# A change to a kernel

A Trainium2 kernel in raw Bass. Each change is traced through the code before it is run; then its result is given, and at the end why.

## The inputs

From the reference program:

~~~python
D_MODEL = 2048
BATCH = 1
SEQ = 256
DEPTH = 2
N_MIXERS = 2
N_GLA_LAYERS = (DEPTH + 1) // 2
N_FOX_LAYERS = DEPTH // 2
GLA_HEADS = 4
GLA_KEY_DIM = D_MODEL // 2
GLA_VAL_DIM = D_MODEL
GLA_HEAD_K = GLA_KEY_DIM // GLA_HEADS
GLA_HEAD_V = GLA_VAL_DIM // GLA_HEADS
GLA_GATE_RANK = 16
GLA_GATE_TEMP = 16.0
GLA_CHUNK = 64
GLA_IN = 2 * GLA_KEY_DIM + 2 * GLA_VAL_DIM + GLA_GATE_RANK
FOX_HEAD_DIM = 128
FOX_HEADS = D_MODEL // FOX_HEAD_DIM
FOX_BLOCK = 128
FOX_IN = 4 * D_MODEL + FOX_HEADS
D_FF = ((8 * D_MODEL + 2) // 3 + 255) // 256 * 256
RMS_EPS = 1e-6
kernel_name = "hybrid_gla_fox_interleaved"
_drawn_inputs = setup_inputs
def setup_inputs(seed: int = 0) -> dict:
    key = jax.random.key(seed)
    ks = jax.random.split(key, 17)
    f32 = jnp.float32
    def nrm(k, shape, scale):
        return jax.random.normal(k, shape, f32) * scale
    D = D_MODEL
    return {
        "x": nrm(ks[0], (BATCH, SEQ, D), 1.0),
        "norm_mix": 1.0 + nrm(ks[1], (DEPTH, D), 0.02),
        "norm_ffn": 1.0 + nrm(ks[2], (DEPTH, D), 0.02),
        "gla_w_in": nrm(ks[3], (N_GLA_LAYERS, D, GLA_IN), D ** -0.5),
        "gla_w_g2": nrm(ks[4], (N_GLA_LAYERS, GLA_GATE_RANK, GLA_KEY_DIM), GLA_GATE_RANK ** -0.5),
        "gla_b_g2": nrm(ks[5], (N_GLA_LAYERS, GLA_KEY_DIM), 0.02),
        "gla_o_gain": 1.0 + nrm(ks[6], (N_GLA_LAYERS, GLA_HEAD_V), 0.02),
        "gla_w_o": nrm(ks[7], (N_GLA_LAYERS, GLA_VAL_DIM, D), GLA_VAL_DIM ** -0.5),
        "fox_w_in": nrm(ks[8], (N_FOX_LAYERS, D, FOX_IN), D ** -0.5),
        "fox_b_f": 1.0 + nrm(ks[9], (N_FOX_LAYERS, FOX_HEADS), 0.1),
        "fox_q_gain": 1.0 + nrm(ks[10], (N_FOX_LAYERS, FOX_HEAD_DIM), 0.02),
        "fox_k_gain": 1.0 + nrm(ks[11], (N_FOX_LAYERS, FOX_HEAD_DIM), 0.02),
        "fox_w_o": nrm(ks[12], (N_FOX_LAYERS, D, D), D ** -0.5),
        "ffn_w_gate": nrm(ks[13], (DEPTH, D, D_FF), D ** -0.5),
        "ffn_w_up": nrm(ks[14], (DEPTH, D, D_FF), D ** -0.5),
        "ffn_w_down": nrm(ks[15], (DEPTH, D_FF, D), D_FF ** -0.5),
    }
def setup_inputs(seed=0):
    import zlib
    import numpy as np
    out = dict(_drawn_inputs(seed))
    spreads = {}
    factors = {'norm_ffn': 3.019,
     'gla_b_g2': 8.0,
     'gla_o_gain': 4.389,
     'fox_b_f': 36.2,
     'fox_q_gain': 32.992,
     'fox_k_gain': 34.592}
    for name, (base, spread) in spreads.items():
        noise = np.random.default_rng([zlib.crc32(name.encode()), seed]).standard_normal(out[name].shape)
        drawn = base * np.exp(spread * noise) if base else spread * noise
        out[name] = __import__('jax').numpy.asarray(drawn.astype(out[name].dtype))
    for name, factor in factors.items():
        out[name] = (out[name] * factor).astype(out[name].dtype)
    return out
~~~

## The kernel

This version passes the check below. Parts that the changes do not touch are left out, as marked.

~~~python
from contextlib import ExitStack
import numpy as np
import concourse.bass as bass
from concourse import mybir
F32 = mybir.dt.float32
F32R = mybir.dt.float32r
U32 = mybir.dt.uint32
ALU = mybir.AluOpType
ACT = mybir.ActivationFunctionType
AX = mybir.AxisListType
P = 128
Q = 32
SLOTS = 4
KC_CHUNK = 2
N = 512
TB = 2
# ... lines 17 to 19 left out
class Lin:
# ... lines 21 to 30 left out
    def v(self):
        return self.base if self.reg is None else self.reg * self.per + self.base
# ... lines 33 to 39 stand in the diff
    CH = KC // KC_CHUNK
    DFF = w_gate.shape[2]
# ... lines 42 to 49 stand in the diff
    FPH = GF // GH
    HD = P
    FH = D // HD
    QT = KD // N
    assert S == TB * P and HV == N and HD == P and R == FH == 16
    C = {}
    c = 0
    for name, chunks in (("gla_in", (2 * QT + 2 * DT) * CH), ("gla_o", DT * CH), ("ffn0", 2 * FT * CH),
                         ("down0", DT * HCH), ("fox_in", 4 * DT * CH), ("fox_o", DT * CH),
                         ("ffn1", 2 * FT * CH), ("down1", DT * HCH)):
        C[name] = c
# ... lines 61 to 107 left out
    with ctx:
        def sb(name, shape, dt=F32):
            return ctx.enter_context(nc.sbuf_tensor(name, shape, dt))
        def sem(name):
            return ctx.enter_context(nc.semaphore(name))
# ... lines 113 to 115 left out
        sb("pad", [P, (-(-(-nc.sbuf_base // 32) * 32)) % ALIGN // 4])
# ... lines 117 to 123 left out
        xt_hi = sb("xt_hi", [P, KC, S], F32R)
        xt_lo = sb("xt_lo", [P, KC, S], F32R)
# ... lines 126 to 133 left out
        gcol = sb("gcol", [P, 84])
        b_f = sb("b_f", [FH, 1])
# ... lines 136 to 151 left out
        def at(name, shape, offset, dt=F32):
# ... lines 153 to 155 left out
        K = 1024
# ... lines 157 to 161 left out
        x_raw = at("x_turned_raw", [P, KC, S], 32 * K)
# ... lines 163 to 172 left out
        NW = Q + R
        NCOLS = KC * NW + P - NW
        wn = at("gla_wn", [P, NCOLS], 54 * K)
# ... lines 176 to 179 left out
        w_g2 = at("gla_w_g2", [2 * Q + R, KD], 78 * K)
        w_g2s = at("gla_w_g2_split", [2 * Q + R, KD], 86 * K, F32R)
        nrS = at("gla_narrow_split", [2 * Q + R, S], 90 * K, F32R)
        nrT = at("gla_narrow_T", [R, S], 91 * K)
        narrow_low = at("narrow_low", [R, S], 84 * K)
        ac = at("gla_ac", [P, GH, P], 86 * K)
# ... lines 186 to 191 left out
        fwn = at("fox_wn", [P, NCOLS], 64 * K)
# ... lines 193 to 198 left out
        def over(name, shape, address, dt=F32):
# ... lines 200 to 220 left out
        c_dram = nc.dram_tensor("minus_c", [FH, S], F32, kind="Internal").ap()
        acc = ctx.enter_context(nc.psum_tensor("acc", [P, 2, TB, N], F32))
        tp = ctx.enter_context(nc.psum_tensor("tp", [P, 4, S], F32))
        wk = ctx.enter_context(nc.psum_tensor("wk", [P, 2, N], F32))
        wk4 = wk[:, :, :].rearrange("p b (f t) -> p (b f) t", t=S)
        landed = [sem(f"chunk_landed_{s}") for s in range(SLOTS)]
# ... lines 227 to 239 stand in the diff
        gate_done = sem("gate_done")
        out_stored = sem("out_stored")
# ... lines 242 to 248 stand in the diff
        e_done, u_done, l_done, la_done, b_done = (sem("exp_done"), sem("u_done"), sem("ln_done"),
                                                   sem("log_gate_done"), sem("running_sum_done"))
# ... lines 251 to 274 left out
        GAIN_MIX0, GAIN_MIX1, GAIN_FFN0, GAIN_FFN1, GAIN_O, BIAS_G, GAIN_QK = 0, 16, 32, 48, 64, 68, 76
        @block.sync
        def _(sp):
            def load(src, row, col, c, j, kept=0):
                slot = j % SLOTS
                wait(sp, lo_done, c + (j - SLOTS + 1 + kept))
                sp.dma_start(
                    raw[:, slot, :].rearrange("p (k n) -> p k n", n=N),
                    src[row:row + KC_CHUNK * P, bass.ds(col, N) if not isinstance(col, int) else slice(col, col + N)]
                    .rearrange("(k p) n -> p k n", p=P)).then_inc(landed[slot], 16)
# ... lines 285 to 289 left out
            def swiglu(layer, c_up, c_down):
# ... lines 291 to 296 left out
                for i in range(DT // 2):
                    for n, (kind, t, j) in enumerate(ORDER[layer][i]):
                        load(w_down[layer], j * KC_CHUNK * P, i * (2 * N) + t * N, Lin(c_down + 2 * HCH * i), n,
                             int(n >= SLOTS and ORDER[layer][i][n - SLOTS][:2] == ("seven", 0)))
            def load_half(h):
                s = slice(h * KC_CHUNK, (h + 1) * KC_CHUNK)
                sp.dma_start(x_raw[:, s, :], x_turned[:, s, :]).then_inc(half_landed[h], 16)
            def load_x(t):
# ... lines 305 to 311 stand in the diff
                    load_half(h)
                for t in x_before.get(j, ()):
                    load_x(t)
                load(gla_w_in[0], j % CH * KC_CHUNK * P, j // CH * N, Lin(C["gla_in"]), j)
            project(gla_w_in[0], 2 * N, 2 * QT + 2 * DT - 2, C["gla_in"] + 2 * CH)
            project(gla_w_o[0], 0, DT, C["gla_o"])
            swiglu(0, C["ffn0"], C["down0"])
            project(fox_w_in[0], 0, 3 * DT, C["fox_in"])
# ... lines 320 to 327 left out
        def _(pe):
# ... lines 329 to 337 left out
            def tile(pair, c, off, hi, lo, chunks=CH, turn_n=None, mid=None, before=None, ready=None,
                     rows_first=False, second=ident, first=None):
                for j in range(chunks):
# ... lines 341 to 345 left out
                    if j == 4:
                        if turn_n is not None:
                            turn(turn_n, second)
                        if mid is not None:
                            mid()
                    if j == 6 and turn_n is not None:
# ... lines 352 to 359 stand in the diff
                    if rows_first and j == chunks - 1:
                        order = [(r, b) for b in range(TB) for r in range(KC_CHUNK)]
                    for r, b in order:
                        k = j * KC_CHUNK + r
                        wh = w_hi[:, slot, r * N:(r + 1) * N]
                        wl = w_lo[:, slot, r * N:(r + 1) * N]
                        o = acc[:, pair, b, :]
                        xh, xl = hi[:, k, b * P:(b + 1) * P], lo[:, k, b * P:(b + 1) * P]
# ... lines 368 to 372 left out
                    last.then_inc(chunk_used, 1)
# ... lines 374 to 377 left out
            def seven_products(c, n, j, step, first, last, ends, layer):
# ... lines 379 to 383 left out
                pe.wait_ge(lo_done, c + n + 1)
# ... lines 385 to 390 left out
                three(acc[:, 0, 0, :], ht_hi[:, k + 1, block0], ht_lo[:, k + 1, block0], w_hi[:, a, lower],
                      w_lo[:, a, lower], False, ends).then_inc(chunk_used, 1)
                pe.wait_ge(lo_done, c + n + 2)
                three(acc[:, 1, 0, :], s_hi[i][:, jj, 3, :], s_lo[i][:, jj, 3, :], w_hi[:, b, lower],
                      w_lo[:, b, lower], first, False).then_inc(chunk_used, 1)
# ... lines 396 to 405 left out
            def gate_up(layer, c_up, i):
# ... lines 407 to 410 left out
                for n, (kind, t, j) in enumerate(ORDER_GU):
                    a = (c.base + n) % SLOTS
                    if kind == "seven" and t == 0:
# ... lines 414 to 416 left out
                        wait(pe, lo_done, c + (n + 1))
# ... lines 418 to 421 left out
                        three(acc[:, 0, 0, :], xt_hi[:, k + 1, block0], xt_lo[:, k + 1, block0], w_hi[:, a, lower],
                              w_lo[:, a, lower], False, last).then_inc(chunk_used, 1)
                        wait(pe, lo_done, c + (n + 2))
# ... lines 425 to 428 left out
                        three(acc[:, 1, 0, :], s_high[:, 3, :], s_low[:, 3, :], w_hi[:, b, lower],
                              w_lo[:, b, lower], first, False).then_inc(chunk_used, 1)
# ... lines 431 to 437 left out
                    elif kind == "one":
                        wait(pe, lo_done, c + (n + 1))
# ... lines 440 to 446 left out
                        last.then_inc(chunk_used, 1)
            def down(c, layer, ready):
                for pp in range(DT // 2):
                    c0 = c + pp * 2 * HCH
                    for n, (kind, t, j) in enumerate(ORDER[layer][pp]):
# ... lines 452 to 459 left out
                        slot = (c0 + n) % SLOTS
                        pe.wait_ge(lo_done, c0 + n + 1)
# ... lines 462 to 474 left out
                        last.then_inc(chunk_used, 1)
            def narrow_product(hl, which):
                pe.wait_ge(narrow_lo, which + 1)
# ... lines 478 to 482 left out
            def rstd_row(which):
                pe.wait_ge(diag_made, which + 1)
# ... lines 485 to 489 left out
            def out_and_ffn(c_o, g_o, c_up, g_up, c_down, g_down, second):
# ... lines 491 to 501 left out
                down(c_down, int(g_down is None), g_up + FT)
# ... lines 503 to 505 left out
            pe.wait_ge(ident_made, 1)
# ... lines 507 to 528 stand in the diff
                pe.matmul(wk[:, 1, 0:TB], flip[:, :], rstd[:, 0, :], start=True, stop=True).then_inc(rstd_flipped, 1)
            levels = ["diag", "far"] + list(LEVELS)
            def z_product(half):
                pe.wait_ge(nr_split, 3)
                pe.wait_ge(g2_lo, 1)
# ... lines 534 to 578 left out
            jobs[slots[first + 2]] = lambda: (turn(Lin(gy), flip), o_product(2))
            jobs[slots[first + 3]] = lambda: (turn(Lin(gy + 1), flip), o_product(3))
# ... lines 581 to 587 stand in the diff
                if (t, 2) in jobs:
                    jobs[t, 2]()
            out_and_ffn(C["gla_o"], G["gla_o"], C["ffn0"], G["ffn0"], C["down0"], G["down0"], flip)
            tile(0, Lin(C["fox_in"]), 0, xt_hi, xt_lo, turn_n=Lin(G["down0"] + DT - 1))
            tile(1, Lin(C["fox_in"]), CH, xt_hi, xt_lo)
            narrow_product(fwn_hl, 1)
            tile(0, Lin(C["fox_in"]), 2 * CH, xt_hi, xt_lo, mid=lambda: rstd_row(1))
            tile(1, Lin(C["fox_in"]), 3 * CH, xt_hi, xt_lo)
            with pe.Fori(2, DT) as i:
                for t in range(2):
                    tile(t, Lin(C["fox_in"], 2 * CH, i), t * CH, xt_hi, xt_lo)
# ... lines 599 to 621 left out
            def pv(g):
                pe.wait_ge(pT_done, 4 * g + 4)
                pe.wait_ge(fv_done, DT)
                if g == 0:
                    pe.wait_ge(max_done, FH)
# ... lines 627 to 643 left out
            jobs[slots[first + 9]] = lambda: (pe.wait_ge(pT_done, FH), turn(Lin(fy)), pv(1))
# ... lines 645 to 652 left out
        def _(ac):
# ... lines 654 to 658 left out
            def hi(c, j):
                slot = (c.base + j) % SLOTS
                cj = c + j
                wait(ac, landed[slot], cj.rounds() * 16 + 16)
                wait(ac, chunk_used, cj + (1 - SLOTS))
                nc.scalar.activation(w_hi[:, slot, :], raw[:, slot, :], ACT.Copy).then_inc(hi_done, 1)
# ... lines 665 to 701 left out
            def down(c, layer, events):
                for pp in range(DT // 2):
                    c0 = c + pp * 2 * HCH
                    for n, (kind, t, j) in enumerate(ORDER[layer][pp]):
                        if (kind, t) == ("seven", 1):
                            slot = (c0 + n) % SLOTS
                            ac.wait_ge(landed[slot], (c0 + n) // SLOTS * 16 + 16)
                            ac.wait_ge(chunk_used, c0 + n + 1 - SLOTS)
                            nc.scalar.activation(w_hi[:, slot, N:2 * N], raw[:, slot, N:2 * N],
                                                 ACT.Copy).then_inc(hi_done, 1)
# ... lines 712 to 716 left out
            def gate_up(layer, c_up, i, silu, turn):
                c = gate_chunk(c_up, i)
                for n, (kind, t, j) in enumerate(ORDER_GU):
                    if (kind, t) == ("seven", 1):
                        slot = (c.base + n) % SLOTS
                        wait(ac, landed[slot], (c + n).rounds() * 16 + 16)
                        wait(ac, chunk_used, c + (n + 1 - SLOTS))
                        nc.scalar.activation(w_hi[:, slot, N:2 * N], raw[:, slot, N:2 * N],
                                             ACT.Copy).then_inc(hi_done, 1)
# ... lines 726 to 743 left out
            def squares(n, norm, t):
                src = stage[:, :, :] if n is not None else xres[:, :, t * N:(t + 1) * N]
# ... lines 746 to 762 left out
            def turn_h(layer, n, t):
                wait(ac, moved, (t + (layer * FT + 1)) * 256)
                dst = ht_hi[:, bass.ds(t.v * 4, 4), :] if t.reg is not None else ht_hi[:, 4 * t.base:4 * t.base + 4, :]
# ... lines 766 to 776 left out
            def scaled(dst, pair, used, scale, func, done, free=None):
                wait(ac, chunk_used, used)
# ... lines 779 to 784 left out
            def narrow_split(src, hl, which):
                ac.wait_ge(narrow_landed[which], 16)
                nc.scalar.activation(hl[:, :], src[:, :], ACT.Copy).then_inc(narrow_hi, 1)
            def narrow_read(which):
                ac.wait_ge(narrow_mm, which + 1)
                nc.scalar.activation(narrow[:, :], wk[0:R, 0, 0:S], ACT.Copy)
                nc.scalar.activation(narrow_low[:, :], wk[Q:Q + R, 0, 0:S], ACT.Copy).then_inc(narrow_out, 1)
            def out_and_ffn(c_o, g_o, c_up, g_up, c_down, g_down, norm, first, first_turn, after):
# ... lines 793 to 798 left out
                def silu(i):
                    count = i if isinstance(i, int) else 0
                    reg = i is not None and not isinstance(i, int)
                    wait(ac, chunk_used, Lin(c_up + CH, 2 * CH, i) if reg else Lin(c_up + (2 * count + 1) * CH))
# ... lines 803 to 830 left out
                if not layer:
                    gain = GAIN_MIX1
                    done = DONE[layer]
                    for t, pp, n in ((0, 0, done[0] + 6), (1, 1, 6), (2, 1, done[1] + 6)):
# ... lines 835 to 855 stand in the diff
                    k = KC_CHUNK * h + kk
                    last = nc.scalar.activation(xt_hi[:, k, :], x_raw[:, k, :], ACT.Copy,
                                                scale=gcol[:, GAIN_MIX0 + k:GAIN_MIX0 + k + 1])
                last.then_inc(half_hi, 1)
            ac.wait_ge(gains_landed, 16)
            c0 = Lin(C["gla_in"])
# ... lines 862 to 870 left out
            def stage_qk(t):
                ac.wait_ge(chunk_used, C["gla_in"] + (t + 1) * CH)
                if t:
                    ac.wait_ge(qk_turned, t)
                for b in range(TB):
                    scale = (qrstd if t < QT else grstd)[:, b:b + 1]
# ... lines 877 to 883 stand in the diff
                for f in range(4):
                    ff = 4 * half + f
                    last = nc.scalar.activation(absz[:, ff, :], wk4[:, f, :], ACT.Abs,
                                                bias=gcol[:, BIAS_G + ff:BIAS_G + ff + 1])
# ... lines 888 to 934 left out
                if (t, 2) in jobs:
                    jobs[t, 2]()
# ... lines 937 to 945 stand in the diff
                            squares(None, 0, tt)
                else:
                    tile(c0, t * CH, lambda: empty(t - 1), None, jobs.get((t, 1)))
            out_and_ffn(C["gla_o"], G["gla_o"], C["ffn0"], G["ffn0"], C["down0"], G["down0"], 1,
                        lambda: empty(2 * QT + 2 * DT - 1), lambda: turn_y(gy + 3, 3, GAIN_O), 2)
            cf = C["fox_in"]
            def raw_squares(t):
                wait(ac, chunk_used, Lin(cf + (t.base + 1) * CH, t.per * CH, t.reg))
# ... lines 954 to 970 left out
            def scale_k(t):
                ac.wait_ge(fqk_turned, t + 1)
                if t == DT:
                    link(nc.scalar.activation(gqk[:, :], gcol[:, GAIN_QK:GAIN_QK + 1], ACT.Copy,
                                              scale=gcol[:, GAIN_QK + DT:GAIN_QK + DT + 1]))
                s = fqk[:, 4 * t:4 * t + 4, :]
                nc.scalar.activation(s, s, ACT.Copy, scale=gqk[:, 0:1]).then_inc(k_scaled, 1)
            tile(Lin(cf), 0, lambda: squares(G["down0"] + 3, 2, 3),
                 lambda: turn_x(G["down0"] + 3, GAIN_MIX1, 3))
# ... lines 980 to 986 stand in the diff
                link(nc.scalar.activation(fz[:, 1, :], fz[:, 0, :], ACT.Abs))
                link(nc.scalar.activation(fz[:, 2, :], fz[:, 1, :], ACT.Exp, scale=-1.0))
# ... lines 989 to 1007 left out
            def prob_read(h0):
                for h in (h0, h0 + 1):
                    ac.wait_ge(prob_turned, h + 1)
                    src = tp[:, 2 * (h % 2):2 * (h % 2) + 2, :].rearrange("p a t -> p (a t)")
                    nc.scalar.activation(pT[:, h, :], src[:, 0:3 * P], ACT.Copy).then_inc(pT_done, 1)
# ... lines 1013 to 1037 left out
        def _(ve):
# ... lines 1039 to 1043 left out
            def lo(c, j):
                slot = (c.base + j) % SLOTS
                wait(ve, hi_done, c + (j + 1))
                nc.vector.tensor_tensor(w_lo[:, slot, :], raw[:, slot, :], w_hi[:, slot, :].bitcast(F32),
                                        ALU.subtract).then_inc(lo_done, 1)
# ... lines 1049 to 1072 left out
            def add_x(n, m, pair, used, t, saved):
                ve.wait_ge(chunk_used, used)
# ... lines 1075 to 1090 left out
            def swap_h(n, first, count):
# ... lines 1092 to 1095 left out
                src = stage[:, :, :].rearrange("p b (k c) -> p b k c", c=P)
                dst = hraw[:, :, :].rearrange("p k (b t) -> p b k t", t=P)
# ... lines 1098 to 1102 left out
            def squares_h(n):
                wait(ve, staged, n + 1)
                dst = ht_sq.rearrange("p j (k b c) -> p b k j c", b=TB, c=Q)
# ... lines 1106 to 1114 left out
            def sums(layer, i):
                src = hraw[:, :, :].rearrange("p i (j r b c) -> p r b j i c", r=KC_CHUNK, b=TB, c=Q)
                a11, a12, a21, a22 = (src[:, r, b] for b in range(TB) for r in range(KC_CHUNK))
                dst = s_raw[i][:, :, :, :].rearrange("p j d (i c) -> p d j i c", c=Q)
# ... lines 1119 to 1123 left out
                nc.vector.tensor_tensor(dst[:, 3], a12, dst[:, 1], ALU.subtract).then_inc(sum_raw, 1)
            def later_sums(layer, i, c_down):
                s = slice(4 * i, 4 * i + 4)
                ve.wait_ge(chunk_used, c_down)
# ... lines 1128 to 1131 left out
                src = h_pair.rearrange("p (j r) (b t) -> p j r b t", r=KC_CHUNK, t=P)
                a11, a12, a21, a22 = (src[:, :, r, b, :] for b in range(TB) for r in range(KC_CHUNK))
                dst = s_raw[i]
# ... lines 1135 to 1137 left out
                nc.vector.tensor_tensor(dst[:, :, 3, :], a12, dst[:, :, 1, :], ALU.subtract).then_inc(sum_raw, 1)
# ... lines 1139 to 1143 left out
            def x_sums(layer):
                for h, raw_ in enumerate(xs_raw):
# ... lines 1146 to 1149 left out
                    src = hraw[:, 0:size, :].rearrange("p (j r) (b t) -> p j r b t", r=KC_CHUNK, t=P)
# ... lines 1151 to 1165 left out
            def gate_up(layer, c_up, i, hidden, turn, swap):
# ... lines 1167 to 1169 left out
                for n, (kind, t, j) in enumerate(ORDER_GU):
# ... lines 1171 to 1189 left out
                    if (kind, t) == ("seven", 1):
                        wait(ve, hi_done, c + (n + 1))
                        nc.vector.tensor_tensor(w_lo[:, a, N:2 * N], raw[:, a, N:2 * N],
                                                w_hi[:, a, N:2 * N].bitcast(F32), ALU.subtract).then_inc(lo_done, 1)
# ... lines 1194 to 1206 left out
                    if n == 15:
# ... lines 1208 to 1215 left out
                        wait(ve, chunk_used, c + GATE_ENDS)
# ... lines 1217 to 1255 left out
            def down(c, layer, events):
                for pp in range(DT // 2):
                    c0 = c + pp * 2 * HCH
                    for n, (kind, t, j) in enumerate(ORDER[layer][pp]):
# ... lines 1260 to 1263 left out
                        elif (kind, t) == ("seven", 1):
                            slot = (c0 + n) % SLOTS
                            ve.wait_ge(hi_done, c0 + n + 1)
                            nc.vector.tensor_tensor(w_lo[:, slot, N:2 * N], raw[:, slot, N:2 * N],
                                                    w_hi[:, slot, N:2 * N].bitcast(F32),
                                                    ALU.subtract).then_inc(lo_done, 1)
# ... lines 1270 to 1291 left out
            def narrow_split(src, hl, which):
                ve.wait_ge(narrow_hi, which + 1)
# ... lines 1294 to 1296 left out
            def sum_narrow(which):
                ve.wait_ge(narrow_out, which + 1)
                nc.vector.tensor_tensor(narrow[:, :], narrow[:, :], narrow_low[:, :],
                                        ALU.add).then_inc(narrow_sum, 1)
                ve.wait_ge(narrow_sum, which + 1)
            def out_and_ffn(c_o, g_o, c_up, g_up, c_down, g_down, m, norm, first, first_turn, saved):
# ... lines 1303 to 1311 left out
                def hidden(i):
                    wait(ve, chunk_used, Lin(c_up + (i.base + 1) * 2 * CH, i.per * 2 * CH, i.reg))
# ... lines 1314 to 1332 left out
                def hidden_joined(i):
                    end = gate_chunk(c_up, i)
                    wait(ve, chunk_used, end)
# ... lines 1336 to 1379 left out
                    swapped(g_down + t, pp, (5, 6, 7, 8) if t % 2 else range(n + 1, n + 5))
                    events[spot(pp, n + 9)] = lambda t=t: turn_x(g_down + t, GAIN_MIX1, t, hraw)
# ... lines 1382 to 1389 stand in the diff
                        out=xt_lo[:, k, :], in0=x_raw[:, k, :],
                        scalar=gcol[:, GAIN_MIX0 + k:GAIN_MIX0 + k + 1], in1=xt_hi[:, k, :].bitcast(F32),
                        op0=ALU.mult, op1=ALU.subtract)
                last.then_inc(half_lo, 1)
            def swap_qk(t, first, count):
# ... lines 1395 to 1397 left out
                src = stage[:, :, :].rearrange("p b (k c) -> p b k c", c=P)
                dst = (qT if t < QT else kT)[:, f:f + 4, :].rearrange("p k (b t) -> p b k t", t=P)
# ... lines 1400 to 1406 left out
            def rstd_diagonal(norm):
# ... lines 1408 to 1411 left out
                for b in range(TB):
                    scale = grstd[:, b:b + 1] if norm == 0 else rstd[:, norm, b:b + 1]
                    last = nc.vector.tensor_scalar(diag[:, b, :], ident[:, :], scale, None, ALU.mult)
                last.then_inc(diag_made, 1)
            def narrow_T_read():
                sum_narrow(0)
# ... lines 1418 to 1424 stand in the diff
                nc.vector.tensor_tensor(nrS[2 * Q:2 * Q + R, :], nrT[:, :], nrS[0:R, :].bitcast(F32),
                                        ALU.subtract).then_inc(nr_split, 1)
                ve.wait_ge(g2_hi, 1)
                s = slice(Q, Q + R)
                nc.vector.tensor_tensor(w_g2s[s, :], w_g2[s, :], w_g2s[s, :].bitcast(F32), ALU.subtract).then_inc(g2_lo, 1)
# ... lines 1430 to 1481 left out
            def keep(m):
# ... lines 1483 to 1486 left out
                if m:
                    src = wk[:, 0, :].rearrange("p (h t) -> p h t", h=GH)
# ... lines 1489 to 1497 left out
                for b in range(TB):
                    dst = a0[:, :, 0:P] if b == 0 else a1[:, :, :]
# ... lines 1500 to 1528 left out
            def after(t):
                if (t, 2) in jobs:
# ... lines 1531 to 1536 stand in the diff
                    narrow_split(wn, wn_hl, 0)
# ... lines 1538 to 1540 left out
            out_and_ffn(C["gla_o"], G["gla_o"], C["ffn0"], G["ffn0"], C["down0"], G["down0"], 4, 1,
                        lambda: after(2 * QT + 2 * DT - 1), lambda: turn_y(gy + 3, 3, GAIN_O), 0)
            cf = C["fox_in"]
            def swap_heads(t, first):
                if first == 0:
                    ve.wait_ge(fqk_staged, t + 1)
                src = stage[:, :, :].rearrange("p b (k c) -> p b k c", c=P)
                dst = fqk[:, 4 * t:4 * t + 4, :].rearrange("p k (b t) -> p b k t", t=P)
# ... lines 1549 to 1562 left out
            def fz_read():
# ... lines 1564 to 1566 left out
                nc.vector.tensor_scalar(fz[:, 0, :], fz[:, 1, :], b_f[:, 0:1], None, ALU.add).then_inc(narrow_T, 1)
# ... lines 1568 to 1598 left out
            def reciprocals():
                ve.wait_ge(prob_done, FH)
# ... lines 1601 to 1631 left out
            def last_x(t, used):
                ve.wait_ge(chunk_used, used)
# ... lines 1634 to 1642 left out
            for b in range(TB):
# ... lines 1644 to 1646 left out
                else:
                    ve.wait_ge(chunk_used, C["down1"] + DT * HCH)
# ... lines 1649 to 1651 left out
        def _(po):
            chain = [0]
            def link(ins):
                ins.then_inc(pool_chain, 1)
                chain[0] += 1
                po.wait_ge(pool_chain, chain[0])
            def rsqrt(out_, v, size, tmp, done):
# ... lines 1659 to 1664 left out
                nc.gpsimd.tensor_tensor(out_, y, t, ALU.mult).then_inc(done, 1)
            def x_rstd(norm):
                po.wait_ge(squared, DT * (norm + 1))
# ... lines 1668 to 1671 left out
            def move(layer, t):
                n = G[f"ffn{layer}"] + t
                po.wait_ge(turned, n + 1)
                po.wait_ge(tp_hi, n)
                po.wait_ge(tp_lo, n)
                if t == 0:
                    po.wait_ge(x_sum_raw, layer + 1)
                elif t <= EARLY:
                    po.wait_ge(sum_raw, layer * SETS[0] + t)
                for i in range(4):
                    for j in range(4):
                        po.dma_start(hraw[Q * j:Q * j + Q, i, :], ht_sq[Q * i:Q * i + Q, j, :]).then_inc(moved, 16)
            def save(n, t):
                po.wait_ge(staged, n + 1)
                nc.gpsimd.tensor_copy(xres[:, :, t * N:(t + 1) * N], stage[:, :, :]).then_inc(x_saved, 1)
            link(nc.gpsimd.memset(ident[:, :], 0.0))
            nc.gpsimd.affine_select(out=ident[:, :], in_=ident[:, :], compare_op=ALU.not_equal, fill=1.0, base=0,
                                    pattern=[[-1, P]], channel_multiplier=1).then_inc(ident_made, 1)
# ... lines 1690 to 1698 stand in the diff
            for m, w in enumerate(LEVELS[:-1]):
                v = masks[:, m, :].rearrange("p (g w) -> p g w", w=w)
# ... lines 1701 to 1712 left out
            po.wait_ge(b_done, 1)
            nc.gpsimd.tensor_tensor(dec[:, :, 0:P], bT[:, :, P - 1:P].to_broadcast([P, GF, P]), bT[:, :, 0:P],
                                    ALU.subtract).then_inc(d_done, 1)
            for m, h in enumerate(LEVELS):
                po.wait_ge(fac_done, m + 1)
# ... lines 1718 to 1725 left out
            for h in range(GH):
                po.wait_ge(o_out, h + 1)
# ... lines 1728 to 1730 left out
            x_rstd(1)
            for t in range(FT):
# ... lines 1733 to 1740 stand in the diff
                                    pattern=[[-1, P]], channel_multiplier=1).then_inc(neg_made, 1)
            def head_scales(t):
                po.wait_ge(head_sum, t + 1)
                rsqrt(hrstd[:, :], hsum[:, :], HD, [psc[:, k, :] for k in range(3)], pool_chain)
                chain[0] += 1
                po.wait_ge(pool_chain, chain[0])
                nc.gpsimd.tensor_tensor(hscale[:, :].rearrange("p (b h) -> p b h", h=4),
                                        hrstd[:, :].rearrange("p (b h) -> p b h", h=4),
                                        rstd[:, 2, :].unsqueeze(2).to_broadcast([P, TB, 4]),
                                        ALU.mult).then_inc(head_rstd, 1)
# ... lines 1751 to 1756 left out
            po.wait_ge(narrow_T, 2)
            po.wait_ge(l_done, 2)
# ... lines 1759 to 1763 left out
            po.wait_ge(c_ready, 1)
            po.dma_start(c_dram, fz[:, 1, :]).then_inc(c_stored, 16)
            for g in range(DT):
                head_scales(4 + g)
                if g == 0:
                    po.wait_ge(c_stored, 16)
                spread_bias(g)
            po.wait_ge(bias_landed, 16 * DT)
            last_half = bias[:, :, P:S]
            nc.gpsimd.affine_select(out=last_half, in_=last_half, compare_op=ALU.is_ge, fill=NEG, base=0,
                                    pattern=[[0, FH], [-1, P]], channel_multiplier=1).then_inc(bias_ready, 1)
# ... lines 1775 to 1779 left out
            for t in range(DT - 1):
                po.wait_ge(staged, G["ffn1"] + FT + t + 1)
# ... lines 1782 to 1789 stand in the diff
    from concourse import mybir as _mybir
    from concourse.bass_utils import run_bass_kernel_spmd as _run
# ... lines 1792 to 1794 left out
    laid = dict(inputs)
    x = _np.asarray(inputs["x"])[0]
    turned = _np.concatenate([x[:P], x[P:][::-1]]).T
    laid["x_turned"] = turned.reshape(-1, P, x.shape[0]).transpose(1, 0, 2)
# ... lines 1799 to 1804 stand in the diff
        args.append(nc.dram_tensor(f"in_{name}_dram", a.shape, _mybir.dt.from_np(a.dtype), kind="ExternalInput").ap())
    args.append(nc.dram_tensor("out_0_dram", inputs["x"].shape, _mybir.dt.float32, kind="ExternalOutput").ap())
    build(nc, *args)
    r = _run(nc, [arrays], core_ids=[0])
    return r.results[0]["out_0_dram"]
~~~

## The check

Each version is built for the chip and then run in the instruction-level simulator with its race detector on. The run must end, and the outputs must be finite and agree with the reference within bounds. A version can fail by a data race, a semaphore race, a deadlock, NaN or inf, wrong values, a read of memory that it has not written, or a refusal by the build. The simulator fills memory that was never written with NaN and refuses most reads of bytes that still belong to an earlier tile.

## Change 1, to the kernel above

~~~diff
--- before.py
+++ after.py
@@ -33,7 +33,8 @@
 def wait(eng, sem, count):
     if count.reg is not None or count.base > 0:
         eng.wait_ge(sem, count.v)
-def build(nc, x, x_turned, gains, gla_w_in, gla_w_g2, gla_w_o, fox_w_in, fox_b_f, fox_w_o, w_gate, w_up, w_down, out):
+def build(nc, x, x_turned, gains, gla_narrow, fox_narrow, gla_w_g2, fox_b_f, gla_w_in, gla_w_o, fox_w_in, fox_w_o, w_gate, w_up,
+          w_down, out):
     S, D = x.shape[1], x.shape[2]
     KC = D // P
     DT = D // N
@@ -42,8 +43,8 @@
     FT = DFF // N
     HC = DFF // P
     HCH = HC // KC_CHUNK
-    R = gla_w_g2.shape[1]
-    KD = gla_w_g2.shape[2]
+    R = P // 8
+    KD = gla_w_g2.shape[1]
     GF = KD // P
     HV = N
     GH = D // HV
@@ -227,13 +228,12 @@
         hi_done, lo_done, chunk_used = sem("hi_done"), sem("lo_done"), sem("chunk_used")
         x_landed = [sem(f"x_landed_{t}") for t in range(DT)]
         half_landed = [sem(f"x_turned_half_landed_{h}") for h in range(CH)]
-        half_hi, half_lo = sem("x_half_hi"), sem("x_half_lo")
+        first_half_hi, half_hi, half_lo = sem("x_first_half_hi"), sem("x_half_hi"), sem("x_half_lo")
         rows_summed, last_stored = sem("last_rows_summed"), sem("last_rows_stored")
         gains_landed, small_landed = sem("gains_landed"), sem("small_landed")
         narrow_landed = [sem("gla_narrow_landed"), sem("fox_narrow_landed")]
         flip_made, rstd_flipped, grstd_ready = sem("flip_made"), sem("rstd_flipped"), sem("gla_rstd_ready")
         ident_made, masks_made, consts_made = sem("ident_made"), sem("masks_made"), sem("consts_made")
-        pad_made = sem("narrow_pad_made")
         staged, turned, tp_hi, tp_lo = sem("staged"), sem("turned"), sem("tp_hi_read"), sem("tp_lo_read")
         squared, x_saved, rstd_ready = sem("squared"), sem("x_saved"), sem("rstd_ready")
         pool_chain, dve_chain, act_chain = sem("pool_chain"), sem("dve_chain"), sem("act_chain")
@@ -242,7 +242,7 @@
         narrow_hi, narrow_lo, narrow_mm, narrow_out = (sem("narrow_hi"), sem("narrow_lo"), sem("narrow_mm"),
                                                        sem("narrow_out"))
         narrow_sum, nr_split = sem("narrow_summed"), sem("narrow_T_split")
-        g2_zero, g2_hi, g2_lo = sem("w_g2_pad_made"), sem("w_g2_high"), sem("w_g2_low")
+        split_zero, g2_hi, g2_lo = sem("narrow_split_zeroed"), sem("w_g2_high"), sem("w_g2_low")
         row_done, narrow_T = sem("rstd_row_done"), sem("narrow_T_ready")
         diag_made = sem("rstd_diagonal_made")
         z_mm, z_abs, z_min = sem("z_product"), sem("z_abs"), sem("z_min")
@@ -305,7 +305,7 @@
                 s = slice(t * N, (t + 1) * N)
                 sp.dma_start(xres[:, :, s], x[0, :, s].rearrange("(b p) n -> p b n", p=P)) \
                     .then_inc(x_landed[t], 16)
-            half_before = {0: (0,), 1: (1,), 2: (2,), 3: (3,), 4: (4,), 5: (5,6,7)}
+            half_before = {1: (1,), 2: (2,), 3: (3,), 4: (4,), 5: (5, 6, 7)}
             x_before = {5: (0,), 6: (1,), 7: (2,), 8: (3,)}
             for j in range(2 * CH):
                 for h in half_before.get(j, ()):
@@ -352,8 +352,8 @@
                         wait(pe, tp_hi, turn_n + 1)
                         wait(pe, tp_lo, turn_n + 1)
                     slot = (c.base + off + j) % SLOTS
-                    if first is not None and j == 0:
-                        first(slot)
+                    if first is not None and j < 2:
+                        first(j, slot)
                         continue
                     wait(pe, lo_done, c + (off + j + 1))
                     order = [(r, b) for r in range(KC_CHUNK) for b in range(TB)]
@@ -507,22 +507,27 @@
             warm_up(20)
             pe.wait_ge(flip_made, 1)
             def first_halves(j):
-                if j:
-                    pe.wait_ge(half_hi, j + 1)
+                if j > 1:
+                    pe.wait_ge(half_hi, j)
                     pe.wait_ge(half_lo, j + 1)
-            def first_chunk(slot):
+            def first_chunks(j, slot):
                 blocks = [(r, b) for r in range(KC_CHUNK) for b in range(TB)]
                 wh, wl = ([w[:, slot, r * N:(r + 1) * N] for r in range(KC_CHUNK)] for w in (w_hi, w_lo))
-                pe.wait_ge(half_hi, 1)
-                pe.wait_ge(hi_done, C["gla_in"] + 1)
+                xh, xl = ([[t[:, KC_CHUNK * j + r, b * P:(b + 1) * P] for b in range(TB)] for r in range(KC_CHUNK)]
+                          for t in (xt_hi, xt_lo))
+                if j:
+                    pe.wait_ge(half_hi, j)
+                else:
+                    pe.wait_ge(first_half_hi, 1)
+                pe.wait_ge(hi_done, C["gla_in"] + j + 1)
                 for r, b in blocks:
-                    pe.matmul(acc[:, 0, b, :], xt_hi[:, r, b * P:(b + 1) * P], wh[r], start=(r == 0), stop=False)
-                pe.wait_ge(half_lo, 1)
+                    pe.matmul(acc[:, 0, b, :], xh[r][b], wh[r], start=(j == 0 and r == 0), stop=False)
+                pe.wait_ge(half_lo, j + 1)
                 for r, b in blocks:
-                    pe.matmul(acc[:, 0, b, :], xt_lo[:, r, b * P:(b + 1) * P], wh[r], start=False, stop=False)
-                pe.wait_ge(lo_done, C["gla_in"] + 1)
+                    pe.matmul(acc[:, 0, b, :], xl[r][b], wh[r], start=False, stop=False)
+                pe.wait_ge(lo_done, C["gla_in"] + j + 1)
                 for r, b in blocks:
-                    last = pe.matmul(acc[:, 0, b, :], xt_hi[:, r, b * P:(b + 1) * P], wl[r], start=False, stop=False)
+                    last = pe.matmul(acc[:, 0, b, :], xh[r][b], wl[r], start=False, stop=False)
                 last.then_inc(chunk_used, 1)
             def flip_rstd():
                 pe.wait_ge(rstd_ready, 1)
@@ -581,7 +586,7 @@
             jobs[slots[first + 4]] = lambda: turn(Lin(gy + 2), flip)
             for t in range(2 * QT + 2 * DT):
                 tile(t % 2, Lin(C["gla_in"]), t * CH, xt_hi, xt_lo, mid=jobs.get((t, 1)),
-                     before=first_halves if t == 0 else None, first=first_chunk if t == 0 else None)
+                     before=first_halves if t == 0 else None, first=first_chunks if t == 0 else None)
                 if t == 0:
                     narrow_product(wn_hl, 0)
                     flip_rstd()
@@ -835,21 +840,17 @@
                         events[spot(pp, n)] = lambda t=t: squares(g_down + t, after, t)
                         events[spot(pp, n + 6)] = lambda t=t: turn_x(g_down + t, GAIN_MIX1, t, hraw)
                 down(c_down, layer, events)
-            def load_narrow(dst, src, which):
-                ac.wait_ge(pad_made, 1 + which)
-                ac.dma_start(dst[:, 0:KC * NW].rearrange("p (k r) -> p k r", r=NW)[:, :, 0:R],
-                             src.rearrange("(k p) r -> p k r", p=P)).then_inc(narrow_landed[which], 16)
+            def load_half(h):
+                s = slice(h * KC_CHUNK, (h + 1) * KC_CHUNK)
+                ac.dma_start(x_raw[:, s, :], x_turned[:, s, :]).then_inc(half_landed[h], 16)
             ac.dma_start(gcol[:, :], gains).then_inc(gains_landed, 16)
+            load_half(0)
             ac.wait_ge(consts_made, 1)
             link(nc.scalar.activation(act[:, 0, 0:2], nhalf[:, 0:2], ACT.Copy))
-            def small_loads(j):
-                if j == 2:
-                    load_narrow(wn, gla_w_in[0][:, 2 * KD + 2 * D:2 * KD + 2 * D + R], 0)
-                elif j == 3:
-                    ac.wait_ge(g2_zero, 1)
-                    for q in range(3):
-                        ac.dma_start(w_g2[q * Q:q * Q + R, :], gla_w_g2[0]).then_inc(small_landed, 16)
-                    ac.dma_start(b_f[:, :], fox_b_f.rearrange("a h -> h a")).then_inc(small_landed, 16)
+            def small_loads():
+                ac.dma_start(wn[:, :], gla_narrow).then_inc(narrow_landed[0], 16)
+                ac.dma_start(w_g2[:, :], gla_w_g2).then_inc(small_landed, 16)
+                ac.dma_start(b_f[:, :], fox_b_f).then_inc(small_landed, 16)
             def half_x(h):
                 ac.wait_ge(half_landed[h], 16)
                 for kk in range(KC_CHUNK):
@@ -877,7 +878,7 @@
                     last = nc.scalar.activation(stage[:, b, :], acc[:, t % 2, b, :], ACT.Copy, scale=scale)
                 last.then_inc(qk_staged, 1)
             def gate_weights():
-                ac.wait_ge(small_landed, 64)
+                ac.wait_ge(small_landed, 32)
                 nc.scalar.activation(w_g2s[:, :], w_g2[:, :], ACT.Copy).then_inc(g2_hi, 1)
             def z_read(half):
                 ac.wait_ge(z_mm, half + 1)
@@ -937,9 +938,11 @@
             for t in range(2 * QT + 2 * DT):
                 if t == 0:
                     for j in range(CH):
-                        half_x(j)
+                        if j:
+                            half_x(j)
                         hi(c0, j)
-                        small_loads(j)
+                        if j == 2:
+                            small_loads()
                         if j == CH - 1:
                             narrow_split(wn, wn_hl, 0)
                         for tt in {6: (0,), 7: (1, 2, 3)}.get(j, ()):
@@ -980,7 +983,7 @@
             ac.wait_ge(rstd_ready, 3)
             ac.wait_ge(x_saved, 2 * DT)
             ac.wait_ge(chunk_used, C["fox_in"])
-            load_narrow(fwn, fox_w_in[0][:, 3 * D:3 * D + FH], 1)
+            ac.dma_start(fwn[:, :], fox_narrow).then_inc(narrow_landed[1], 16)
             ac.wait_ge(turned, G["down0"] + DT)
             def forget():
                 ac.wait_ge(narrow_T, 2)
@@ -1382,8 +1385,17 @@
                 down(c_down, layer, events)
             ve.wait_ge(gains_landed, 16)
             c0 = Lin(C["gla_in"])
+            def first_high():
+                ve.wait_ge(half_landed[0], 16)
+                for k in range(KC_CHUNK):
+                    last = nc.vector.tensor_scalar(xt_hi[:, k, :], x_raw[:, k, :],
+                                                   gcol[:, GAIN_MIX0 + k:GAIN_MIX0 + k + 1], None, ALU.mult)
+                last.then_inc(first_half_hi, 1)
             def half_x(h):
-                ve.wait_ge(half_hi, h + 1)
+                if h:
+                    ve.wait_ge(half_hi, h)
+                else:
+                    ve.wait_ge(first_half_hi, 1)
                 for kk in range(KC_CHUNK):
                     k = KC_CHUNK * h + kk
                     last = nc.vector.scalar_tensor_tensor(
@@ -1418,7 +1430,7 @@
                 ve.wait_ge(row_done, 1)
                 nc.vector.tensor_tensor(nrT[:, :], narrow[:, :], wk[0:R, 1, 0:S], ALU.mult).then_inc(narrow_T, 1)
                 ve.wait_ge(narrow_T, 1)
-                ve.wait_ge(g2_zero, 2)
+                ve.wait_ge(split_zero, 1)
                 for q in range(2):
                     nc.vector.tensor_copy(nrS[q * Q:q * Q + R, :], nrT[:, :]).then_inc(nr_split, 1)
                 ve.wait_ge(nr_split, 2)
@@ -1531,6 +1543,7 @@
                     jobs[t, 2]()
             for t in range(2 * QT + 2 * DT):
                 if t == 0:
+                    first_high()
                     for j in range(CH):
                         half_x(j)
                         lo(c0, j)
@@ -1690,9 +1703,7 @@
             link(nc.gpsimd.memset(flip[:, :], 0.0))
             nc.gpsimd.affine_select(out=flip[:, :], in_=flip[:, :], compare_op=ALU.not_equal, fill=1.0, base=1 - P,
                                     pattern=[[1, P]], channel_multiplier=1).then_inc(flip_made, 1)
-            nc.gpsimd.memset(wn[:, :], 0.0).then_inc(pad_made, 1)
-            nc.gpsimd.memset(w_g2[:, :], 0.0).then_inc(g2_zero, 1)
-            nc.gpsimd.memset(nrS[:, :].bitcast(F32), 0.0).then_inc(g2_zero, 1)
+            nc.gpsimd.memset(nrS[:, :].bitcast(F32), 0.0).then_inc(split_zero, 1)
             link(nc.gpsimd.memset(nhalf[:, :], -0.5))
             nc.gpsimd.memset(ones[:, :], 1.0).then_inc(consts_made, 1)
             x_rstd(0)
@@ -1733,8 +1744,6 @@
                 move(0, t)
             for t in range(DT):
                 save(G["down0"] + t, t)
-            po.wait_ge(chunk_used, C["fox_in"])
-            nc.gpsimd.memset(fwn[:, :], 0.0).then_inc(pad_made, 1)
             x_rstd(2)
             link(nc.gpsimd.memset(masks[:, 0, :], 0.0))
             nc.gpsimd.affine_select(out=masks[:, 0, :], in_=masks[:, 0, :], compare_op=ALU.is_ge, fill=NEG, base=0,
@@ -1782,8 +1791,8 @@
                 po.dma_start(out[0, :, t * N:(t + 1) * N].rearrange("(b p) n -> p b n", p=P), stage[:, :, :]) \
                     .then_inc(out_stored, 16)
             po.wait_ge(out_stored, 16 * (DT - 1))
-_INS = ['x', 'x_turned', 'gains', 'gla_w_in', 'gla_w_g2', 'gla_w_o', 'fox_w_in', 'fox_b_f', 'fox_w_o', 'ffn_w_gate',
-        'ffn_w_up', 'ffn_w_down']
+_INS = ['x', 'x_turned', 'gains', 'gla_narrow', 'fox_narrow', 'gla_w_g2', 'fox_b_f', 'gla_w_in', 'gla_w_o', 'fox_w_in',
+        'fox_w_o', 'ffn_w_gate', 'ffn_w_up', 'ffn_w_down']
 def kernel(**inputs):
     import numpy as _np
     import concourse.bacc as _bacc
@@ -1799,6 +1808,16 @@
     rows = [_np.asarray(inputs[n]).reshape(-1, P) for n in ("norm_mix", "norm_ffn", "gla_o_gain", "gla_b_g2")]
     rows += [_np.asarray(inputs[n]).reshape(1, P) for n in ("fox_q_gain",) * 4 + ("fox_k_gain",) * 4]
     laid["gains"] = _np.concatenate(rows).T
+    d, r = x.shape[1], P // 8
+    kd = _np.asarray(inputs["gla_w_g2"]).shape[2]
+    def padded(w):
+        w = _np.pad(w.reshape(-1, P, r), ((0, 0), (0, 0), (0, Q)))
+        return _np.pad(w.transpose(1, 0, 2).reshape(P, -1), ((0, 0), (0, P - Q - r)))
+    laid["gla_narrow"] = padded(_np.asarray(inputs["gla_w_in"])[0][:, 2 * kd + 2 * d:2 * kd + 2 * d + r])
+    laid["fox_narrow"] = padded(_np.asarray(inputs["fox_w_in"])[0][:, 3 * d:3 * d + r])
+    laid["gla_w_g2"] = _np.pad(_np.stack([_np.asarray(inputs["gla_w_g2"])[0]] * 3),
+                               ((0, 0), (0, Q - r), (0, 0))).reshape(3 * Q, kd)[:2 * Q + r]
+    laid["fox_b_f"] = _np.asarray(inputs["fox_b_f"]).reshape(r, 1)
     for name in _INS:
         a = _np.ascontiguousarray(laid[name])
         arrays[f"in_{name}_dram"] = a
~~~

### Trace

1. Inventory, in diff order.
- `build` gains `gla_narrow` and `fox_narrow` and reorders its arguments. `R` becomes `P // 8`, and `KD` becomes `gla_w_g2.shape[1]`.
- Semaphores: `first_half_hi` and `split_zero` are new; `pad_made` and `g2_zero` go.
- SP: `half_before` loses entry 0.
- PE: `tile` calls `first(j, slot)` for j < 2. `first_halves` waits change, and `first_chunks` replaces `first_chunk`.
- ScalarE: it issues `load_half(0)`, `small_loads` has no pad waits, the `small_landed` wait is 32, `half_x(0)` is skipped, and `fwn` is loaded directly.
- VectorE: `first_high` is new, and `half_x(0)` waits on `first_half_hi`. The `nrS` guard becomes `split_zero` 1.
- Pool: the memsets of `wn`, `w_g2` and `fwn` go, and so does a `chunk_used` wait.
- Host: padded arrays and a new `_INS` order.

2. Do the arguments line up? `_INS` is x, x_turned, gains, gla_narrow, fox_narrow, gla_w_g2, fox_b_f, gla_w_in, gla_w_o, fox_w_in, fox_w_o, gate, up, down, then the output. The signature has the same order. `R` = 16 and `FH` = 16, so the assert holds.

3. Host shapes for the narrow weights. `padded` takes [2048, 16] to (16, 128, 16), pads the last axis by 32 to 48, transposes to (128, 16, 48), flattens to 768, and adds 128 - 32 - 16 = 80, giving 848. `NCOLS = KC * NW + P - NW` = 768 + 128 - 48 = 848. Column 48k + r holds row k*128 + p, which is what the removed rearrange gave. The GLA slice starts at 2*1024 + 2*2048 = 6144, the old `2 * KD + 2 * D`; the fox slice starts at 3*D as before. Every column that the memset zeroed now arrives as zero.

4. `gla_w_g2` on the host: a stack (3, 16, 1024), padded to (3, 32, 1024), reshaped to (96, 1024) and cut to 80 rows. The tile is `[2 * Q + R, KD]` = [80, 1024]. The copies sit at rows 0, 32 and 64, like the three removed DMAs, and shape[1] = 1024 gives the right `KD`. `fox_b_f` (16, 1) matches `b_f` [16, 1].

5. The `small_landed` count. Two DMAs add 16 each, for a total of 32, and `ac.wait_ge(small_landed, 32)` asks for both in full. The DMA page of the Trainium skill warns that a partial count on a shared semaphore proves nothing. Here the full sum of everything ever posted is awaited, so no early satisfaction exists. `b_f` is first needed at the fox phase in `fz_read`, well after the ScalarE wait; VectorE inherits it through `ve.wait_ge(g2_hi, 1)`. Lines 1564 to 1566 are left out.

6. Who writes half 0 of `x_raw`, and who waits? ScalarE issues `load_half(0)` into `half_landed[0]` before any wait, and SP no longer issues it, so the count is 16 from one DMA. `first_high` does `ve.wait_ge(half_landed[0], 16)` and stands after `ve.wait_ge(gains_landed, 16)`, which covers `gcol`. SP loads halves 1 to 7 at j = 1, 2, 3, 4, 5, all different bytes.

7. Is `first_high` a legal instruction with a usable result? It is a `tensor_scalar`, SBUF to SBUF, [128, 256], with a [P, 1] fp32 scalar, the form `rstd_diagonal` uses. The output is F32R. Does VectorE round on such a write, so that the later difference is a true low part? The existing split of `nrT` writes `nrS` with `nc.vector.tensor_copy` and then subtracts `nrS[0:R, :].bitcast(F32)`, so VectorE already makes a high part this way. The low part subtracts whatever was stored, so the pair stays consistent.

8. Same-engine dependence. The VectorE page of the Trainium skill says the drain does not protect a read after a write. `half_x(0)` reads `xt_hi[:, 0:2]`, which `first_high` wrote. It starts with `ve.wait_ge(first_half_hi, 1)`, and the increment rides on the k = 1 instruction. The k = 0 instruction carries none, but VectorE is a strict FIFO, and the existing halves use the same last-only increment across an engine boundary.

9. `half_hi` counts. ScalarE now increments for h = 1 to 7, so half h is done at count h.
- VectorE h = 1 waits 1, h = 4 waits 4, h = 7 waits 7.
- PE chunk 0 waits `first_half_hi` 1 and `half_lo` 1. Chunk 1 waits `half_hi` 1 and `half_lo` 2.
- PE chunks 2 to 7 wait `half_hi` j and `half_lo` j + 1, so chunk 7 asks for 7 and 8, both reached.
- A wait on 8 in an unprinted line would hang; none is printed.

10. PE arithmetic. With j = 0, `start` is true at r = 0 for b = 0 and b = 1, each its own 2 KiB bank of `acc[:, 0, b, :]`. At j = 1 start is always false, so nothing is cleared. Operands use k = 2j + r, and the weights come from `slot` 0 and then 1. `hi_done` is awaited at 1 and 2, `lo_done` at 1 and 2, and `chunk_used` rises once per call, followed by `continue`. Three products per chunk are kept.

11. Start-up cycle check. ScalarE runs hi(0), half 1, hi(1), half 2, hi(2), small loads. VectorE runs first_high, low half 0, lo(0), low half 1, lo(1). hi(0) to hi(3) need no `chunk_used`; hi(4) needs chunk 0, which needs `first_half_hi`, `half_lo` 1, `hi_done` 1 and `lo_done` 1. SP's chunk 4 load asks `lo_done` 1. No loop of waits closes.

12. The narrow buffers at the start. `wn` spans 54 KiB to about 57.3 KiB, `w_g2` 78 to 82 KiB, and `x_raw` 32 to 48 KiB. With their memsets gone, the DMAs are the sole initial writers of all bytes. ScalarE reads after `narrow_landed[0]` 16 or `small_landed` 32; VectorE's narrow split follows through `narrow_hi`. `nrS` still needs zero rows 16 to 31 and 48 to 63. Its memset increments `split_zero`, and VectorE waits for 1 before writing.

13. `fwn` at 64 KiB: could an FFN user of those bytes still be active? The old memset stood behind Pool's four saves and `chunk_used`. ScalarE now waits `rstd_ready` 3, `x_saved` 2*DT and `chunk_used` at `C["fox_in"]`, which contains all of that. The DMA covers the same 3392 bytes as the memset. The `pad_made` waits were removed with their increments.

14. Removing Pool's `chunk_used` wait also frees `x_rstd(2)` and the `masks` memset. Can they run before down0 ends? The saves wait for the last down0 `staged`, made by `add_x` behind `chunk_used`, and `x_rstd(2)` waits `squared` 12, whose last part follows that staging. The `masks` address is left out, but the fill still follows these.

15. Weighing. Every changed count, shape and address closes on printed lines. The riskiest new access is PE's read of `xt_hi` half 0 written by VectorE, closed by `pe.wait_ge(first_half_hi, 1)`; next is the direct `fwn` load, closed by ScalarE's three waits. The residue lies in unprinted waits on `half_hi` or `small_landed`. The forecast is a pass.

Verdict before the run: it passes the check (chance of passing: 90 in 100).

### Result

The version passed the check. It also gave the right result on a Trainium2 chip.

## Why change 1 passed

A near version failed with a semaphore race:

~~~text
SemaphoreRace: DVE (I-12465) waits for semaphore $119 x_half_hi >= 1, which can be met by Activation (I-9710) (incremented it to 1) and also by DVE (I-12463) (incremented it to 2): on hardware the wait may pass after either.
~~~

From that version to this one:

~~~diff
--- before.py
+++ after.py
@@ -229,5 +229,5 @@
         x_landed = [sem(f"x_landed_{t}") for t in range(DT)]
         half_landed = [sem(f"x_turned_half_landed_{h}") for h in range(CH)]
-        half_hi, half_lo = sem("x_half_hi"), sem("x_half_lo")
+        first_half_hi, half_hi, half_lo = sem("x_first_half_hi"), sem("x_half_hi"), sem("x_half_lo")
         rows_summed, last_stored = sem("last_rows_summed"), sem("last_rows_stored")
         gains_landed, small_landed = sem("gains_landed"), sem("small_landed")
@@ -509,5 +509,5 @@
             def first_halves(j):
                 if j > 1:
-                    pe.wait_ge(half_hi, j + 1)
+                    pe.wait_ge(half_hi, j)
                     pe.wait_ge(half_lo, j + 1)
             def first_chunks(j, slot):
@@ -516,5 +516,8 @@
                 xh, xl = ([[t[:, KC_CHUNK * j + r, b * P:(b + 1) * P] for b in range(TB)] for r in range(KC_CHUNK)]
                           for t in (xt_hi, xt_lo))
-                pe.wait_ge(half_hi, j + 1)
+                if j:
+                    pe.wait_ge(half_hi, j)
+                else:
+                    pe.wait_ge(first_half_hi, 1)
                 pe.wait_ge(hi_done, C["gla_in"] + j + 1)
                 for r, b in blocks:
@@ -1388,7 +1391,10 @@
                     last = nc.vector.tensor_scalar(xt_hi[:, k, :], x_raw[:, k, :],
                                                    gcol[:, GAIN_MIX0 + k:GAIN_MIX0 + k + 1], None, ALU.mult)
-                last.then_inc(half_hi, 1)
+                last.then_inc(first_half_hi, 1)
             def half_x(h):
-                ve.wait_ge(half_hi, h + 1)
+                if h:
+                    ve.wait_ge(half_hi, h)
+                else:
+                    ve.wait_ge(first_half_hi, 1)
                 for kk in range(KC_CHUNK):
                     k = KC_CHUNK * h + kk
~~~

The weak spot is that high half 0 now comes from VectorE while halves 1 to 7 still come from ScalarE. The near version posted both to one counter: `last.then_inc(half_hi, 1)` in `first_high` and again in ScalarE's `half_x`. Its run reports DVE (I-12465) waiting for `x_half_hi >= 1`, which Activation (I-9710) or DVE (I-12463) can meet. That is likely `half_x(0)`'s `ve.wait_ge(half_hi, h + 1)`. ScalarE's half 1 needs its own `half_landed[1]`, `gains_landed` and ScalarE's place in program order, none of which follows `first_high`. A count of 1 therefore does not say which half is written. PE's `pe.wait_ge(half_hi, j + 1)` at j = 0 had the same doubt; the message does not name it.

Here `first_high` posts `last.then_inc(first_half_hi, 1)`. For high half 0, VectorE's `half_x(0)` and PE's chunk 0 wait on that semaphore and not on `half_hi`. `half_hi` has one incrementing engine, and half h is waited for as `half_hi` h: 1 for half 1, 7 for half 7. The deciding rule, that a wait must not be reachable by either of two engines' unordered increments alone, comes from the message.

The trace in hindsight. The forecast was right. Steps 8 and 9 decided it: they give `first_half_hi` as the guard of half 0 for both readers and recount `half_hi` as 1 to 7. Step 15 names PE's read of half 0 and its closing wait, which is where the near version had the same ambiguous count. The trace never states that mixing two engines on `half_hi` was the danger avoided. Steps 5, 9 and 14 leaned partly on left-out lines (`fz_read`, other waits on `half_hi`, the `masks` address); the pass settles these doubts for the simulator, and the chip run gave the right result.

To carry over. When part of a sequence of increments moves to another engine, check every wait on that semaphore for a count that either engine could supply first. If the moved part gets its own semaphore, recount every remaining wait on the old one, first to last.
